# A change to a kernel

A Trainium2 kernel in raw Bass. Each change is traced through the code before it is run; then its result is given, and at the end why.

## The inputs

From the reference program:

~~~python
D_MODEL = 1024
BATCH = 1
SEQ = 1024
DEPTH = 1
DEC_BATCH = 8
DEC_SEQ = 1
PAST_LEN = 2048
PAGE_SIZE = 128
HEAD_DIM = 64
N_Q_HEADS = 8
N_KV_HEADS = 2
GQA_GROUP = N_Q_HEADS // N_KV_HEADS
ATTN_WIDTH = N_Q_HEADS * HEAD_DIM
KV_WIDTH = N_KV_HEADS * HEAD_DIM
WINDOW = 128
ROT_DIM = HEAD_DIM // 4
ROPE_THETA = 500000.0
N_REC_HEADS = 4
REC_DK = 128
REC_DV = 128
REC_WIDTH = N_REC_HEADS * REC_DK
REC_VWIDTH = N_REC_HEADS * REC_DV
REC_CHUNK = 64
MIX_WIDTH = ATTN_WIDTH + REC_VWIDTH
IN_SIZES = (ATTN_WIDTH, KV_WIDTH, KV_WIDTH, REC_WIDTH, REC_WIDTH, REC_VWIDTH, REC_VWIDTH)
IN_WIDTH = sum(IN_SIZES)
SPLIT_POINTS = tuple(int(s) for s in np.cumsum(IN_SIZES)[:-1])
D_FF = -(-8 * D_MODEL // (3 * 256)) * 256
EPS = 1e-6
kernel_name = 'hymba_swa_sink_hgrn2_decode_step'
F32 = jnp.float32
_drawn_inputs = setup_inputs
def setup_inputs(seed: int = 0) -> dict:
    key = jax.random.key(seed)
    ks = jax.random.split(key, 20)
    w_keep = min(WINDOW, PAST_LEN)
    nrm = jax.random.normal
    return {
        'x_prompt': nrm(ks[0], (BATCH, SEQ, D_MODEL), F32),
        'x_sample': nrm(ks[1], (DEC_BATCH, DEC_SEQ, D_MODEL), F32),
        'cache_k_win': nrm(ks[2], (DEPTH, DEC_BATCH, w_keep, N_KV_HEADS, HEAD_DIM), F32),
        'cache_v_win': nrm(ks[3], (DEPTH, DEC_BATCH, w_keep, N_KV_HEADS, HEAD_DIM), F32),
        'state_hgrn': 0.5 * nrm(ks[4], (DEPTH, DEC_BATCH, N_REC_HEADS, REC_DK, REC_DV), F32),
        'w_in': nrm(ks[5], (DEPTH, D_MODEL, IN_WIDTH), F32) * D_MODEL ** -0.5,
        'w_out': nrm(ks[6], (DEPTH, MIX_WIDTH, D_MODEL), F32) * MIX_WIDTH ** -0.5,
        'w_gate': nrm(ks[7], (DEPTH, D_MODEL, D_FF), F32) * D_MODEL ** -0.5,
        'w_up': nrm(ks[8], (DEPTH, D_MODEL, D_FF), F32) * D_MODEL ** -0.5,
        'w_down': nrm(ks[9], (DEPTH, D_FF, D_MODEL), F32) * D_FF ** -0.5,
        'norm_pre_mix': 1.0 + 0.02 * nrm(ks[10], (DEPTH, D_MODEL), F32),
        'norm_post_mix': 1.0 + 0.02 * nrm(ks[11], (DEPTH, D_MODEL), F32),
        'norm_pre_ffn': 1.0 + 0.02 * nrm(ks[12], (DEPTH, D_MODEL), F32),
        'norm_post_ffn': 1.0 + 0.02 * nrm(ks[13], (DEPTH, D_MODEL), F32),
        'attn_sinks': nrm(ks[14], (DEPTH, N_Q_HEADS), F32),
        'rec_lb': 0.5 * nrm(ks[15], (DEPTH + 1, REC_WIDTH), F32),
        'rec_out_norm': 1.0 + 0.02 * nrm(ks[16], (DEPTH, N_REC_HEADS, REC_DV), F32),
    }
def setup_inputs(seed=0):
    import zlib
    import numpy as np
    out = dict(_drawn_inputs(seed))
    spreads = {}
    factors = {'norm_post_mix': 3.39,
     'norm_pre_ffn': 3.478,
     'norm_post_ffn': 4.751,
     'attn_sinks': 3.609,
     'rec_out_norm': 3.352}
    for name, (base, spread) in spreads.items():
        noise = np.random.default_rng([zlib.crc32(name.encode()), seed]).standard_normal(out[name].shape)
        drawn = base * np.exp(spread * noise) if base else spread * noise
        out[name] = __import__('jax').numpy.asarray(drawn.astype(out[name].dtype))
    for name, factor in factors.items():
        out[name] = (out[name] * factor).astype(out[name].dtype)
    return out
~~~

## The kernel

This version passes the check below. Parts that the changes do not touch are left out, as marked.

~~~python
import math
import numpy as np
import concourse.bass as bass
from concourse import mybir
F32 = mybir.dt.float32
F32R = mybir.dt.float32r
U8 = mybir.dt.uint8
ALU = mybir.AluOpType
ACT = mybir.ActivationFunctionType
AX = mybir.AxisListType
P = 128
DM = 1024
SEQ, DECB = 1024, 8
ROWS = SEQ + DECB
KT = DM // P
HD, NQ, NKV = 64, 8, 2
GRP = NQ // NKV
WIN = 128
NREC, RD = 4, 128
DFF = 2816
FT = DFF // P
CH = 3
CW = ROWS // CH
NBLK = SEQ // P
RT = NBLK + 1
LEVELS = 7
# ... lines 27 to 31 left out
NEG = -1.0e30
# ... lines 33 to 35 left out
TILES = [("k", 0), ("v", 0)] + [("q", t) for t in range(4)]
# ... lines 37 to 39 left out
NIN = len(TILES)
NOUT = DM // P
N12 = NIN + NOUT
LEAD = 4
ORDER = [(n, c) for c in range(CH) for n in range(LEAD)] + [(n, c) for n in range(LEAD, NIN) for c in range(CH)]
UNITS = NIN * CH
LAST_UNIT = [max(u for u, (m, _) in enumerate(ORDER) if m == n) for n in range(NIN)]
NORM_ROWS = {0: (0, 1, 2), 1: (3,), 2: (4,), 3: (5,), 4: (6,), 5: (7,), 6: (8,)}
TICKS = 2 * UNITS
AT0 = 16
# ... lines 50 to 61 stand in the diff
    return (P * i, P if i < NBLK else DECB)
def shape_constants():
    ident = np.eye(P, dtype=np.float32)
    perm = np.zeros((P, P), np.float32)
    half = ROT // 2
    for b in range(0, P, HD):
        for d in range(half):
            perm[b + d + half, b + d] = -1.0
# ... lines 70 to 73 left out
    amask = np.where(band, 0.0, NEG).astype(np.float32)
# ... lines 75 to 80 left out
    cos, sin = np.ones((P, ROWS), np.float32), np.zeros((P, ROWS), np.float32)
# ... lines 82 to 85 left out
def build(nc, t_in, t_out):
# ... lines 87 to 96 left out
    mix, o = at("mix", [P, KT, ROWS], F32, o)
# ... lines 98 to 100 left out
    ident, o = at("ident", [P, P], F32, o)
# ... lines 102 to 112 left out
    rnorm = small("rnorm", [P, NREC])
# ... lines 114 to 152 left out
    amask, o = at("amask", [P, 2 * WIN], F32, o)
# ... lines 154 to 163 left out
    cos, oo = at("cos", [P, ROWS], F32, at_krow)
    sin, oo = at("sin", [P, ROWS], F32, oo)
    perm, _ = at("perm", [P, P], F32, at_krow - 2 * 4096 - 4064)
    kwin, _ = at("kwin", [P, P], F32, at_krow - 2 * 4096)
    lmask32, _ = at("lmask32", [P, LEVELS, P], F32, at_krow - 4096)
# ... lines 169 to 173 left out
    xr0b, _ = at("xr0b", [P, DM], F32, at_prob)
    hr0b, _ = at("hr0b", [P, DM], F32, at_krow - 2 * 4096)
# ... lines 176 to 181 left out
    gb0, _ = at("gb0", [P, DM], F32, at_hq)
# ... lines 183 to 188 left out
    ib, _ = at("ib", [DECB, DECB, P], F32, region + 8256)
    orn = hk
# ... lines 191 to 201 left out
    xr, o = at("xr", [P, 2, DM], F32, o)
    tr, o = at("tr", [P, 2, DM], F32, o)
# ... lines 204 to 206 left out
    x2r, o = at("x2r", [P, 2, DM], F32, o)
    assert o <= end - 2 * 4096
    x2b, _ = at("x2b", [P, RT, DM], F32, base)
# ... lines 210 to 218 left out
    pair = [nc.alloc_psum_tensor(f"pair{i}", [P, 2, 512], F32) for i in range(4)]
    bank = [pair[i // 2][:, i % 2, :] for i in range(8)]
    J = [bank[0], bank[1]]
    BS, BP, BO, BR = bank[2], bank[3], bank[4], bank[5]
    BL = [bank[6], bank[7]]
    NB = [bank[2], bank[3], bank[6], bank[7]]
    sems = {}
    def sem(name):
        if name not in sems:
            sems[name] = nc.alloc_semaphore(name)
        return sems[name]
# ... lines 230 to 241 left out
    def cols(c):
        return slice(CW * c, CW * c + CW)
# ... lines 244 to 248 left out
    def weight_parts(n):
        dst = raw[:, n % 2]
# ... lines 251 to 274 left out
    def unit_index(kind, m, c):
        return ORDER.index((TILES.index((kind, m)), c))
    def split_at(tick):
        out = [n for n, t in ((4, 19), (5, 21), (NIN, 118), (NIN + 1, 121), (NIN + 2, 124), (NIN + 3, 126), (NIN + 4, 128),
                              (NIN + 5, 130)) if t == tick]
        if tick % 6 == 1 and 6 <= tick // 6 + 2 < NIN:
            out.append(tick // 6 + 2)
        return sorted(out)
# ... lines 283 to 296 stand in the diff
        if d % 2 == 0:
            for step, i in (("PT", d // 2 - 1), ("OT", d // 2 - 2), ("S", d // 2)):
                if 0 <= i < NITEM:
# ... lines 300 to 303 left out
    def recurrence_steps(tick):
        out = []
        for h in range(NREC):
            d = tick - (HG0 + HGS * h)
            if d in (-4, -1):
                out.append(("it" + "ab"[d == -1], h))
            if d == -1:
                out.append(("prep", h))
            if d == 0:
# ... lines 313 to 325 stand in the diff
        out = []
        if tick % 2 == 1 and (tick - 3) // 2 in ROPE_UNITS and tick >= 3:
            out.append(("rot", ROPE_UNITS.index((tick - 3) // 2)))
        out += [("vt", n) for n, t in enumerate((12, 22, 24)) if t == tick]
# ... lines 330 to 332 left out
    def sample_steps(tick):
# ... lines 334 to 336 left out
        for h in range(NREC):
            d = tick - (SR0 + SRS * h)
            out += [(s, h) for s, v in (("r_turn", 0), ("r_outer", 2), ("r_o", 4)) if d == v]
        d = tick - (SR0 + SRS * NREC)
        out += [(s,) for s, v in (("r_rows", 0), ("r_cols", 2)) if d == v]
        return out
    def y_added(i):
        by_vector = i in Y_VECTOR
# ... lines 345 to 350 stand in the diff
    @blk.sync
    def _(sp):
        def load_x(i):
            if i >= 3:
                sp.wait_ge(sem("h_rows"), i - 2)
            sp.dma_start(xr_first(i), x_rows(i)).then_inc(sem(f"x0_in{i % 3}"), 16)
        def load_weight(n):
            if n >= 2:
                sp.wait_ge(sem("w_split"), n - 1)
            for dst, src in weight_parts(n):
                sp.dma_start(dst, src).then_inc(sem(f"raw_in{n % 2}"), 16)
        load_x(0)
        sp.dma_start(gb0[:], gain("norm_pre_mix")).then_inc(sem("g_in"), 16)
        sp.dma_start(ident[:], t_in["c_ident"]).then_inc(sem("id_in"), 16)
# ... lines 365 to 375 stand in the diff
            sp.dma_start(lbl[:, l, :], t_in["rec_lb"][l].rearrange("(h p) -> p h", p=P), allow_slow_non_contiguous=True).then_inc(sem("const_in"), 16)
        sp.dma_start(rnorm[:], t_in["rec_out_norm"][0].rearrange("h v -> v h"), allow_slow_non_contiguous=True).then_inc(sem("const_in"), 16)
        for b in range(DECB):
            sp.dma_start(sinkc[NQ * b:NQ * b + NQ, :], t_in["attn_sinks"].rearrange("o h -> h o"), allow_slow_non_contiguous=True).then_inc(sem("const_in"), 16)
        for i in range(6, RT):
            load_x(i)
        stores = 0
        for tick in range(TICKS):
# ... lines 384 to 391 left out
            if tick == AT0 + 2 * NITEM + 5:
                sp.wait_ge(sem("at_out"), NITEM)
                sp.wait_ge(sem("kw_out"), 1)
                for dst, cache, new in ((ks, "cache_k_win", kn_s), (vs, "cache_v_win", vrow[:, NBLK, :])):
                    sp.dma_start(dst[0:P - 1, :, :], t_in[cache][0, :, 1:WIN].rearrange("b w n d -> w b (n d)"))\
                      .then_inc(sem("win_in"), 16)
                    for b in range(DECB):
                        sp.dma_start(dst[P - 1:P, b, :], new[b:b + 1, :]).then_inc(sem("win_in"), 16)
            if tick == SA0:
                sp.wait_ge(sem("win_in"), WIN_LOADS)
                for src, dst in ((ks, "k_s"), (vs, "v_s")):
                    sp.dma_start(t_out[dst][0].rearrange("b w n d -> w b (n d)"), src[:]).then_inc(sem("stored"), 16)
            for step in sample_steps(tick + 1):
                if step[0] == "r_turn":
# ... lines 406 to 411 left out
                    sp.dma_start(st[:], t_in["state_hgrn"][0, :, h].rearrange("b k v -> k b v")).then_inc(sem("st_in"), 16)
# ... lines 413 to 449 left out
        for i in range(RT):
# ... lines 451 to 458 left out
            sp.wait_ge(sem("x2"), i + 1)
            r, w = rows_of(i)
            sp.dma_start(x2d[r:r + w, :], x2r[0:w, i % 2, :]).then_inc(sem(f"x2_out{i % 2}"), 16)
# ... lines 462 to 473 left out
        sp.wait_ge(sem("up_mm"), 6 * GROUPS)
# ... lines 475 to 477 left out
        sp.dma_start(x2b[0:DECB, NBLK, :], x2d[SEQ:ROWS, :]).then_inc(sem("x2_back1"), 16)
        for i in range(RT):
            sp.wait_ge(*y_added(i))
            sp.dma_start(y_rows(i), x2b[0:rows_of(i)[1], i, :]).then_inc(sem("y_out"), 16)
        sp.wait_ge(sem("y_out"), 16 * RT)
    @blk.gpsimd
    def _(pool):
        def weight_lo(n, slot=None):
            hi, lo = w_tiles(n) if slot is None else (w_hi[:, slot], w_lo[:, slot])
            pool.wait_ge(sem("w_hi_done"), n + 1)
            pool.tensor_tensor(lo, raw[:, (n if slot is None else slot) % 2], hi.bitcast(F32), ALU.subtract)\
                .then_inc(sem("w_split"), 1)
# ... lines 490 to 493 left out
        pool.wait_ge(sem("const_in"), NCONST)
        pool.tensor_copy(lmask[:], lmask32[:]).then_inc(sem("lmask_done"), 1)
        for tick in range(TICKS):
            for step in recurrence_steps(tick):
                if step[0] == "prep":
# ... lines 499 to 502 left out
                    for n in range(1, LEVELS + 1):
                        src = r_f[:, 0:SEQ] if n == 1 else g_level(n - 1)
                        if n > 1:
                            pool.wait_ge(sem("g_prod"), LEVELS * h + n - 1)
                        v = src.rearrange("p (b e) -> p b e", e=2)
# ... lines 508 to 515 stand in the diff
                .then_inc(sem("h_lo_done"), 1)
        def down_lo_tile(g, j):
            pool.wait_ge(sem("d_hi_done"), 2 * g + j + 1)
            pool.tensor_tensor(d_lo[:, j, :], draw[:, j, :], d_hi[:, j, :].bitcast(F32), ALU.subtract)\
# ... lines 520 to 535 stand in the diff
            if slot in DOWN_SLOTS:
                down_lo_tile(0, DOWN_SLOTS.index(slot))
        def down_lo(g):
# ... lines 539 to 555 left out
        for i in range(RT):
            if i not in Y_VECTOR:
# ... lines 558 to 560 left out
                pool.tensor_tensor(x2b[0:w, i, :], ty[0:w, i % 4, :], x2b[0:w, i, :], ALU.add).then_inc(sem("y_pool"), 1)
    @blk.scalar
    def _(act):
        def copy(out, in_):
            return act.activation(out, in_, ACT.Copy)
        def weight_hi(n, slot=None, count=None, used=None):
            hi = w_tiles(n)[0] if slot is None else w_hi[:, slot]
            part = (n if slot is None else slot) % 2
            act.wait_ge(sem(f"raw_in{part}"), raw_count[n] if count is None else count)
            if used is not None:
                act.wait_ge(sem(used[0]), used[1])
            elif NIN + 2 <= n < NIN + 6:
                act.wait_ge(sem("o_mm"), NREC)
                act.wait_ge(sem("s_os"), NREC)
                act.wait_ge(sem("st_out"), 16 * NREC)
                act.wait_ge(sem("stp_out"), 16 * NREC)
            elif n >= N12:
                act.wait_ge(sem("unit"), UNITS + 2 * NOUT + (0, 1, 6, 7)[n - N12] + 1)
            elif n >= NIN + 6:
                act.wait_ge(sem("unit"), LAST_UNIT[n - 8] + 1)
            elif n >= 4:
                act.wait_ge(sem("unit"), LAST_UNIT[n - 4] + 1)
            copy(hi, raw[:, part]).then_inc(sem("w_hi_done"), 1)
# ... lines 584 to 586 left out
        def squares(i):
            r, w = rows_of(i)
            act.wait_ge(sem(f"x0_in{i % 3}"), 16 * (i // 3 + 1))
            if i >= 3:
                act.wait_ge(sem("n_tr"), 2 * (i - 2))
            act.activation(hr_first(i), xr_first(i), ACT.Square, accum_out=ss[0:w, 0, i:i + 1]).then_inc(sem("n_ss"), 1)
            root(std[0:w, 0, i:i + 1], ss[0:w, 0, i:i + 1], 1.0 / DM, "n_ss", i + 1).then_inc(sem("n_std"), 1)
        def high(i, tr_sem, hi_sem, banks):
            r, w = rows_of(i)
            for kk in range(2):
                q = 2 * i + kk
                act.wait_ge(sem(tr_sem), q + 1)
                copy(act_hi[:, 4 * kk:4 * kk + 4, r:r + w],
                     banks[q % len(banks)].rearrange("p (k r) -> p k r", k=4)[:, :, 0:w]).then_inc(sem(hi_sem), 1)
# ... lines 601 to 604 left out
        def unit_read(u):
            kind, m, c = unit_of(u)
            act.wait_ge(sem("unit"), u + 1)
            src = J[u % 2][:, 0:CW]
            if kind == "k":
                copy(kraw[:, cols(c)], src).then_inc(sem("unit_act"), 1)
            elif kind == "v":
                copy(vt[:, cols(c)], src).then_inc(sem("unit_act"), 1)
            elif kind == "q":
                copy(mix[:, m, cols(c)], src).then_inc(sem("unit_act"), 1)
            elif kind == "ri":
# ... lines 616 to 620 left out
                copy(r_i[:, cols(c)], src).then_inc(sem("unit_act"), 1)
            else:
# ... lines 623 to 625 left out
                act.activation(th[:, s % 2, :], src, ACT.Tanh, scale=0.5).then_inc(sem("unit_act"), 1)
        def mix_high(c):
            act.wait_ge(sem("at_out"), NITEM)
            act.wait_ge(sem("s_mixed"), 1)
            copy(act_hi[:, 0:4, cols(c)], mix[:, 0:4, cols(c)]).then_inc(sem("mix_hi"), 1)
            act.wait_ge(sem("th_read"), units_before(SILU, UNITS - CH + c + 1))
            if c == CH - 1:
                act.wait_ge(sem("mix_done"), 1)
# ... lines 634 to 642 stand in the diff
                act.wait_ge(sem("lb_in"), 1)
                act.activation(lbt[:, 2:4, :], lbt[:, 0:2, :], ACT.Exp).then_inc(sem("lb_exp"), 1)
            for n in split_at(tick):
                weight_hi(n)
            for step in rot_steps(tick):
                if step[0] == "vt":
                    act.wait_ge(sem("v_turned"), step[1] + 1)
                    b0, n = V_GROUPS[step[1]]
                    if n == 4:
                        copy(vrow[:, b0:b0 + 4, :], BR.rearrange("p (b d) -> p b d", b=4)).then_inc(sem("v_rows"), 1)
                    else:
                        copy(vrow[0:DECB, b0, :], BR[0:DECB, 0:P]).then_inc(sem("v_rows"), 1)
                if step[0] == "kw":
                    act.wait_ge(sem("kw_mm"), 1)
                    copy(kn_s[:, :], BR[0:DECB, P:2 * P])
                    copy(kwin[:], BR[:, 0:P]).then_inc(sem("kw_out"), 1)
            for step, i in attention_steps(tick):
# ... lines 660 to 677 left out
                elif step == "OT":
                    act.wait_ge(sem("at_ot"), i + 1)
                    copy(mix[:, t, P * j:P * j + P], BO[:, P:2 * P]).then_inc(sem("at_out"), 1)
            for step in recurrence_steps(tick):
                h = step[1]
                if step[0] in ("ita", "itb"):
# ... lines 684 to 687 left out
                    copy(irow[:, 4 * a:4 * a + 4, :], BR.rearrange("p (b d) -> p b d", b=4)).then_inc(sem("i_rows"), 1)
                if step[0] in ("kta", "ktb"):
                    a = step[0] == "ktb"
                    act.wait_ge(sem("k_turned"), 2 * h + a + 1)
                    copy(krow[:, 4 * a:4 * a + 4, :], BR.rearrange("p (b d) -> p b d", b=4)).then_inc(sem("k_rows"), 1)
# ... lines 693 to 723 left out
                    act.activation(px[0:n, :], BP[0:n, 0:P], ACT.Square, accum_out=sst[0:n, 5:6]).then_inc(sem("so_ss"), 1)
                    root(sst[0:n, 6:7], sst[0:n, 5:6], 1.0 / (4 * RD), "so_ss", 1).then_inc(sem("so_std"), 1)
            if tick % 2:
# ... lines 727 to 734 stand in the diff
                act.wait_ge(sem("hf_done"), q - 1)
            act.activation(sg[:, e, :], bank[e][:, 0:CW], ACT.Silu).then_inc(sem("gate_done"), 1)
        def hidden_hi(q, j, c, e):
            act.wait_ge(sem("hf_done"), q + 1)
            copy(h_hi[:, j, cols(c)], hf[:, e, :]).then_inc(sem("h_hi_done"), 1)
        for slot in range(SLOTS):
            for step, i in row_steps(slot):
# ... lines 742 to 749 left out
                if step == "mid":
                    act.wait_ge(sem("x2"), i + 1)
# ... lines 752 to 754 left out
                if step == "in":
                    high(i, "h2_tr", "h2_hi", bank[6:8])
            if slot < 24:
                m, c = slot % NOUT, slot // NOUT
                u = UNITS + slot
# ... lines 760 to 766 stand in the diff
                if slot % 2 == 0:
                    gate(q, q % 2, q < 2)
                else:
                    hidden_hi(q, q % 2, q // 2, q % 2)
            if slot in DOWN_SLOTS:
                j = DOWN_SLOTS.index(slot)
                act.wait_ge(sem("h2_rows"), RT)
# ... lines 774 to 809 left out
    def _(pe):
# ... lines 811 to 827 left out
        def take_br(sem_name, value):
            nonlocal br_free
            if br_free is not None:
                pe.wait_ge(sem(br_free[0]), br_free[1])
            br_free = (sem_name, value)
        bl_free = None
        def take_bl(sem_name, value):
            nonlocal bl_free
            if bl_free is not None:
                pe.wait_ge(sem(bl_free[0]), bl_free[1])
            bl_free = (sem_name, value)
        for tick in range(TICKS):
            u, half = tick // 2, tick % 2
            n, c = ORDER[u]
            if half == 0:
# ... lines 843 to 845 left out
                if u < LEAD * CH:
                    pe.wait_ge(sem("n_lo"), 2 * min(RT, chunk_of_rows(c)))
# ... lines 848 to 852 left out
            mm = products(J[u % 2][:, 0:CW], w_tiles(n), c, 4 * half, 4 * half + 4)
            if half:
                mm.then_inc(sem("unit"), 1)
            for step in rot_steps(tick):
# ... lines 857 to 863 stand in the diff
                    src = kraw[:, cols(c)] if kind == "k" else mix[:, m, cols(c)]
                    take_br("rot_read", r + 1)
                    pe.matmul(BR[:, 0:CW], perm[:], src, start=True, stop=True).then_inc(sem("rot_mm"), 1)
                if step[0] == "vt":
                    b0, nb = V_GROUPS[step[1]]
                    pe.wait_ge(sem("unit_act"), unit_index("v", 0, 1 if step[1] == 0 else 2) + 1)
                    take_br("v_rows", step[1] + 1)
# ... lines 871 to 874 left out
                if step[0] == "kw":
                    pe.wait_ge(sem("rope"), ROPE_UNITS.index(unit_index("k", 0, 2)) + 1)
# ... lines 877 to 881 left out
            for step, i in attention_steps(tick):
                t, j, e = i // NBLK, i % NBLK, i % 2
                kbs = (1,) if j == 0 else (0, 1)
                if step == "S":
                    c = (P * (j + 1) - 1) // CW
                    pe.wait_ge(sem("rope"), 1 + max(ROPE_UNITS.index(unit_index(*x, c)) for x in (("k", 0), ("q", t))))
                    if i == 0:
                        pe.wait_ge(sem("n_lo"), 2 * RT)
# ... lines 890 to 892 left out
                    if j == 0:
                        pe.matmul(out[:, :, WIN:], mix[:, t, 0:P], kt2[:, :, 0:P], start=True, stop=True).then_inc(sem("at_s"), 1)
# ... lines 895 to 918 left out
            for step in recurrence_steps(tick):
# ... lines 920 to 958 left out
                if step[0] == "u":
# ... lines 960 to 962 left out
                    for c in range(NBLK):
                        mm = pe.matmul(BL[c // 4][:, P * (c % 4):P * (c % 4) + P], krow[:, c, :], irow[:, c, :], start=True, stop=True)
                    mm.then_inc(sem("u_mm"), 1)
                if step[0] == "o":
                    take_bl("o_norm", h + 1)
                    for c in range(NBLK):
                        out = BL[c // 4][:, P * (c % 4):P * (c % 4) + P]
                        mm = pe.matmul(out, ast[:, c, :], irow[:, c, :], start=True, stop=(c == 0))
# ... lines 971 to 984 stand in the diff
                    pe.wait_ge(sem("at_out"), NITEM)
                    for a, b in ((0, BS), (1, BP)):
                        for c in range(4):
                            mm = pe.transpose(b[:, P * c:P * c + P], ks[:, 4 * a + c, :], ident[:])
# ... lines 989 to 995 left out
                if step[0] == "s_turn":
                    pe.wait_ge(sem("s_scored"), 1)
                    pe.transpose(BP[0:DECB * NQ, 0:P], stx[:], ident[:]).then_inc(sem("s_turn"), 1)
                if step[0] == "s_back":
                    pe.wait_ge(sem("s_prob"), 1)
                    pe.transpose(BP[:, 0:DECB * NQ], px[:], ident[0:DECB * NQ, 0:DECB * NQ]).then_inc(sem("s_back"), 1)
# ... lines 1002 to 1028 left out
                if step[0] == "r_rows":
                    pe.wait_ge(sem("s_os"), NREC)
                    pe.transpose(BP[0:NREC * DECB, 0:P], o_s[:].rearrange("p h b -> p (h b)"), ident[:]).then_inc(sem("so_turned"), 1)
                if step[0] == "r_cols":
                    n = NREC * DECB
                    pe.wait_ge(sem("so_norm"), 1)
                    pe.transpose(BP[:, 0:n], px[0:n, :], ident[0:n, 0:n]).then_inc(sem("so_cols"), 1)
# ... lines 1036 to 1040 left out
        for slot in range(SLOTS):
            for step, i in row_steps(slot):
                if step == "out":
                    pe.wait_ge(sem("unit_act"), UNITS + NOUT * min(CH, (P * i + rows_of(i)[1] - 1) // CW + 1))
                    if i:
                        pe.wait_ge(sem("p_t"), i)
                    cols_to_rows(i, pair[2], "p_tr")
                if step == "in":
                    pe.wait_ge(sem("h2_rows"), i + 1)
                    rows_to_cols(tr[0:rows_of(i)[1], i % 2, :], i, bank[6:8], "h2_tr", "h2_lo")
            if slot < 24:
# ... lines 1052 to 1060 left out
                products(J[u % 2][:, 0:CW], w_tiles(n), c, 0, KT).then_inc(sem("unit"), 1)
            else:
# ... lines 1063 to 1066 left out
                if c == 0:
                    pe.wait_ge(sem("w_split"), N12 + 2 * j + k + 1)
# ... lines 1069 to 1073 left out
                products(bank[2 * k + q % 2][:, 0:CW], (w_hi[:, s4], w_lo[:, s4]), c, 0, KT).then_inc(sem(("gate_mm", "up_mm")[k]), 1)
        def up(g):
            for j in range(2):
                for c in range(CH):
                    q = 6 * g + 3 * j + c
                    e = (3 * j + c) % 2
                    for k in range(2):
                        if c == 0:
                            pe.wait_ge(sem("w_split"), 4 * g + (N12 + 2 * j + k + 1))
                        pe.wait_ge(sem(("gate_done", "hf_done")[k]), q - 1)
                        s4 = (N12 + 2 * j + k) % 4
                        products(bank[2 * k + e][:, 0:CW], (w_hi[:, s4], w_lo[:, s4]), c, 0, KT)\
# ... lines 1086 to 1107 stand in the diff
        down(0, True, False)
        with pe.Fori(1, GROUPS - 1) as g:
            up(g)
            down(g, False, False)
        up(GROUPS - 1)
        down(GROUPS - 1, False, True)
        for i in range(len(LAST_ROWS), RT):
            last_rows(i)
    @blk.vector
    def _(dve):
# ... lines 1118 to 1123 left out
        def norm_rows(i):
# ... lines 1125 to 1129 left out
            dve.scalar_tensor_tensor(out=hr_first(i), in0=xr_first(i), scalar=rstd[0:w, 0, i:i + 1],
                                     in1=gb0[0:w, :], op0=ALU.mult, op1=ALU.mult).then_inc(sem("h_rows"), 1)
        def low(i, hi_sem, lo_sem, banks):
            r, w = rows_of(i)
            for kk in range(2):
                q = 2 * i + kk
                dve.wait_ge(sem(hi_sem), q + 1)
                dve.tensor_tensor(act_lo[:, 4 * kk:4 * kk + 4, r:r + w],
                                  banks[q % len(banks)].rearrange("p (k r) -> p k r", k=4)[:, :, 0:w],
                                  act_hi[:, 4 * kk:4 * kk + 4, r:r + w].bitcast(F32), ALU.subtract).then_inc(sem(lo_sem), 1)
# ... lines 1140 to 1145 stand in the diff
            then(dve.tensor_scalar(nsink[:], sink[:], -1.0, None, ALU.mult))
            dve.wait_ge(sem("lb_exp"), 1)
            then(dve.tensor_tensor(lbt[:, 5, :], lbt[:, 2, :], lbt[:, 3, :], ALU.add))
            then(dve.reciprocal(lbt[:, 6, :], lbt[:, 5, :]))
            then(dve.tensor_tensor(lbt[:, 4, :], lbt[:, 2, :], lbt[:, 6, :], ALU.mult))
            then(dve.tensor_scalar(lbt[:, 5, :], lbt[:, 4, :], -0.5, 0.5, ALU.mult, ALU.add))
            then(dve.tensor_tensor(lbt[:, 6, :], lbt[:, 4, :], lbt[:, 5, :], ALU.add))
        f_scale, f_shift = lbt[:, 5, :], lbt[:, 6, :]
# ... lines 1154 to 1160 stand in the diff
            then(dve.tensor_tensor(x, x, cos[:, cols(c)], ALU.mult))
            ins = dve.tensor_tensor(tmp, BR[:, 0:CW], sin[:, cols(c)], ALU.mult)
            ins.then_inc(sem("rot_read"), 1)
            dve.wait_ge(sem("rot_read"), r + 1)
            if kind == "q":
                dve.tensor_tensor(x, x, tmp, ALU.add).then_inc(sem("rope"), 1)
            else:
# ... lines 1168 to 1170 left out
                dve.tensor_tensor(kt2[HD:P, 1, cols(c)], kraw[HD:P, cols(c)], tmp[HD:P, :], ALU.add).then_inc(sem("rope"), 1)
        sm_rope = hk
        def unit_read(u):
            kind, m, c = unit_of(u)
            src = J[u % 2][:, 0:CW]
            if kind == "ri":
                if c == CH - 1:
                    dve.wait_ge(sem("unit_act"), u + 1)
                    dve.tensor_copy(i_s[:, m, :], r_i[:, SEQ:ROWS]).then_inc(sem("s_saved"), 1)
# ... lines 1180 to 1183 left out
            if kind == "rf":
                if m and c == 0:
                    dve.wait_ge(sem("g_prod"), LEVELS * (m - 1) + 1)
                dve.tensor_scalar(r_f[:, cols(c)], th[:, s % 2, :], f_scale[:, m:m + 1], f_shift[:, m:m + 1],
                                  ALU.mult, ALU.add).then_inc(sem("th_read"), 1)
                dve.wait_ge(sem("th_read"), s + 1)
                if c == CH - 1:
                    dve.tensor_copy(f_s[:, m, :], r_f[:, SEQ:ROWS]).then_inc(sem("f_done"), 1)
                    dve.tensor_scalar(k_s[:, m, :], r_f[:, SEQ:ROWS], -1.0, 1.0, ALU.mult, ALU.add).then_inc(sem("ks_saved"), 1)
            elif kind == "rq":
                if m and c == 0:
                    dve.wait_ge(sem("diag_mm"), m)
                dve.scalar_tensor_tensor(out=r_q[:, cols(c)], in0=th[:, s % 2, :], scalar=1.0, in1=src,
                                         op0=ALU.add, op1=ALU.mult).then_inc(sem("th_read"), 1)
# ... lines 1198 to 1200 left out
            else:
                w = CW if c < CH - 1 else CW - DECB
                dve.scalar_tensor_tensor(out=th[:, s % 2, :], in0=th[:, s % 2, :], scalar=1.0, in1=src,
                                         op0=ALU.add, op1=ALU.mult).then_inc(sem("g_gate"), 1)
                dve.wait_ge(sem("g_gate"), units_before(("rg",), u) + 1)
                dve.wait_ge(sem("o_cols"), 2 * (m + 1))
                dst = mix[:, 4 + m, CW * c:CW * c + w]
                if c == CH - 1:
                    then(dve.tensor_copy(g_s[:, m, :], th[:, s % 2, w:CW]))
                dve.tensor_tensor(dst, dst, th[:, s % 2, 0:w], ALU.mult).then_inc(sem("th_read"), 1)
        def decay(h, n):
# ... lines 1212 to 1219 left out
            dve.tensor_tensor(qv[:, :, 1, :], qv[:, :, 1, :], bc(gv[:, :, 0].unsqueeze(2), [P, nb, hs]), ALU.mult)
            dve.tensor_tensor(kv[:, :, 0, :], kv[:, :, 0, :], bc(gv[:, :, 1].unsqueeze(2), [P, nb, hs]), ALU.mult)\
                .then_inc(sem("hq_step"), 1)
        def mix_low(c):
            for kk in range(2):
                dve.wait_ge(sem("mix_hi"), 2 * c + kk + 1)
                dve.tensor_tensor(act_lo[:, 4 * kk:4 * kk + 4, cols(c)], mix[:, 4 * kk:4 * kk + 4, cols(c)],
# ... lines 1227 to 1235 stand in the diff
                if step[0] == "rot":
                    rope(step[1])
            for step, i in attention_steps(tick):
                t, j, e = i // NBLK, i % NBLK, i % 2
                k0 = WIN if j == 0 else 0
                if step == "S":
# ... lines 1242 to 1250 left out
                    dve.tensor_tensor(tsum[:, e, :], sink[:, t:t + GRP + 1:GRP], negm[:, e, :], ALU.add).then_inc(sem("at_max"), 1)
# ... lines 1252 to 1255 left out
                elif step == "PV":
# ... lines 1257 to 1259 left out
                    dve.tensor_tensor(orow[:], BO[:, 0:P].rearrange("p (g d) -> p g d", g=2),
                                      bc(rden[:, e, :].unsqueeze(2), [P, 2, HD]), ALU.mult).then_inc(sem("at_or"), 1)
            for step in recurrence_steps(tick):
                h = step[1]
                if step[0] == "prep":
                    dve.wait_ge(sem("f_done"), h + 1)
                    if h:
                        dve.wait_ge(sem("o_turned"), 2 * h)
                    dve.tensor_tensor(hq[:], r_q[:, 0:SEQ], r_f[:, 0:SEQ], ALU.mult)
                    dve.tensor_scalar(hk[:], r_f[:, 0:SEQ], -1.0, 1.0, ALU.mult, ALU.add).then_inc(sem("hq_prep"), 1)
# ... lines 1270 to 1280 left out
                if step[0] == "level":
# ... lines 1282 to 1289 left out
                    dve.copy_predicated(av[:, :, :, 1, :], bc(mv.unsqueeze(1), [P, NBLK, nb, hs]),
                                        BL[n % 2].rearrange("p (c b s) -> p c b s", c=NBLK, s=hs)).then_inc(sem("level_read"), 1)
# ... lines 1292 to 1307 left out
                if step[0] == "o":
                    dve.wait_ge(sem("o_std"), h + 1)
                    then(dve.reciprocal(orstd[:], ostd[:]))
                    then(dve.tensor_scalar(orstd[:], orstd[:], 0.25, None, ALU.mult))
                    for a in range(2):
                        ins = dve.tensor_tensor(orn[:, 4 * P * a:4 * P * a + 4 * P].rearrange("p (b t) -> p b t", b=4),
# ... lines 1314 to 1324 stand in the diff
                    dve.wait_ge(sem("qp_zero"), 1)
                    dve.wait_ge(sem("at_out"), NITEM)
                    for g in range(NKV):
                        ins = dve.tensor_copy(qp[HD * g:HD * g + HD, :, GRP * g:GRP * g + GRP].rearrange("p b t -> p t b"),
                                              mix[HD * g:HD * g + HD, 0:GRP, SEQ:ROWS])
                    ins.then_inc(sem("qp_done"), 1)
                if step[0] == "s_turn":
# ... lines 1332 to 1335 left out
                    dve.tensor_tensor(sst[0:n, 2:3], sinkc[:, 0:1], sst[0:n, 1:2], ALU.add).then_inc(sem("s_max"), 1)
# ... lines 1337 to 1339 left out
                    dve.tensor_scalar(px[:], px[:], sst[0:n, 4:5], None, ALU.mult).then_inc(sem("s_prob"), 1)
# ... lines 1341 to 1346 left out
                if step[0] == "r_turn":
# ... lines 1348 to 1353 left out
                    dve.tensor_tensor(ib[:], bc(ki[:, 1, :].unsqueeze(1), [DECB, DECB, P]),
                                      bc(ident[0:DECB, 0:DECB].unsqueeze(2), [DECB, DECB, P]), ALU.mult).then_inc(sem("s_ib"), 1)
                if step[0] == "r_outer":
                    h = step[1]
                    dve.wait_ge(sem("s_outer"), h + 1)
                    for a, b in ((0, BS), (1, BO)):
                        dve.tensor_tensor(st[:, 4 * a:4 * a + 4, :], st[:, 4 * a:4 * a + 4, :], b.rearrange("p (b d) -> p b d", b=4),
                                          ALU.add).then_inc(sem("s_state"), 1)
# ... lines 1362 to 1365 left out
                if step[0] == "r_rows":
# ... lines 1367 to 1369 left out
                    dve.tensor_scalar(px[0:n, :], BP[0:n, 0:P], sst[0:n, 7:8], 0.25, ALU.mult, ALU.mult).then_inc(sem("so_norm"), 1)
# ... lines 1371 to 1375 left out
            if tick % 2:
                unit_read(tick // 2)
                c = tick // 2 - (UNITS - CH)
                if c == CH - 1:
                    dve.tensor_tensor(mix[:, 4:8, SEQ:ROWS], o_s[:], g_s[:], ALU.mult).then_inc(sem("mix_done"), 1)
                if c >= 0:
                    mix_low(c)
        def hidden(q, e, first=False):
            dve.wait_ge(sem("up_mm"), q + 1)
            dve.wait_ge(sem("gate_done"), q + 1)
            if not first:
                dve.wait_ge(sem("h_lo_done"), q - 1)
            dve.tensor_tensor(hf[:, e, :], bank[2 + e][:, 0:CW], sg[:, e, :], ALU.mult).then_inc(sem("hf_done"), 1)
        for slot in range(SLOTS):
            for step, i in row_steps(slot):
                r, w = rows_of(i)
                if step == "out":
                    dve.wait_ge(sem("p_std"), i + 1)
                    then(dve.reciprocal(rstd[0:w, 0, i:i + 1], std[0:w, 0, i:i + 1]))
                    if i == 0:
                        dve.wait_ge(sem("g_in"), 48)
# ... lines 1397 to 1402 stand in the diff
                    dve.scalar_tensor_tensor(out=tr[0:w, i % 2, :], in0=x2r[0:w, i % 2, :], scalar=rstd[0:w, 1, i:i + 1],
                                             in1=gb2[0:w, :], op0=ALU.mult, op1=ALU.mult).then_inc(sem("h2_rows"), 1)
                if step == "in":
                    low(i, "h2_hi", "h2_lo", bank[6:8])
# ... lines 1407 to 1409 left out
        def last_rows(i):
            r, w = rows_of(i)
            dve.wait_ge(sem("y_std"), i + 1)
            then(dve.reciprocal(rstd[0:w, 1, i:i + 1], std[0:w, 1, i:i + 1]))
            if i == 0:
                dve.wait_ge(sem("g_in"), 64)
            dve.scalar_tensor_tensor(out=ty[0:w, i % 4, :].rearrange("p (a b) -> p a b", a=2), in0=pair[i % 2][0:w, :, :],
                                     scalar=rstd[0:w, 1, i:i + 1], in1=gbl[0:w, :].rearrange("p (a b) -> p a b", a=2),
                                     op0=ALU.mult, op1=ALU.mult).then_inc(sem("y_t"), 1)
            if i in Y_VECTOR:
                dve.wait_ge(sem("y_t"), i + 1)
                dve.wait_ge(*x2_back(i))
                dve.tensor_tensor(x2b[0:w, i, :], ty[0:w, i % 4, :], x2b[0:w, i, :], ALU.add).then_inc(sem("y_vector"), 1)
        def up(g):
            for j in range(2):
                for c in range(CH):
                    hidden(6 * g + (3 * j + c), (3 * j + c) % 2)
# ... lines 1427 to 1443 stand in the diff
            down(g)
        up(GROUPS - 1)
        down(GROUPS - 1, False, True)
        for i in range(len(LAST_ROWS), RT):
            last_rows(i)
# ... lines 1449 to 1452 left out
def kernel(**inputs):
# ... lines 1454 to 1458 left out
    t_in = {name: nc.dram_tensor(f"{name}_dram", a.shape, mybir.dt.from_np(a.dtype), kind="ExternalInput").ap()
# ... lines 1460 to 1464 left out
~~~

## The check

Each version is built for the chip and then run in the instruction-level simulator with its race detector on. The run must end, and the outputs must be finite and agree with the reference within bounds. A version can fail by a data race, a semaphore race, a deadlock, NaN or inf, wrong values, a read of memory that it has not written, or a refusal by the build. The simulator fills memory that was never written with NaN and refuses most reads of bytes that still belong to an earlier tile.

## Change 1, to the kernel above

~~~diff
--- before.py
+++ after.py
@@ -50,12 +50,15 @@
 NITEM = 4 * NBLK
 HG0, HGS = 55, 18
 SA0 = 88
-SR0, SRS = 98, 6
+SR0, SRS = 99, 6
 SLOTS = 24 + 12
 ROW_OUT = (9, 11, 17, 19, 21, 24, 25, 27, 29)
 ROW_IN = (12, 14, 20, 22, 24, 27, 28, 30, 32)
 DOWN_SLOTS = (33, 34)
-LAST_ROWS = [(1, 1), (1, 3), (2, 1), (2, 3), (2, 5)]
+CHUNKS = tuple((CW * c, CW) for c in range(CH))
+LAST_CHUNKS = ((0, CW), (CW, CW), (2 * CW, 7 * P - 2 * CW), (7 * P, ROWS - 7 * P))
+LAST_ROWS = [9, 11, 17, 19, 22, 25, 29]
+X2_VECTOR = (5, 8)
 Y_VECTOR = (6, 8)
 GROUPS = FT // 2
 def rows_of(i):
@@ -283,14 +286,14 @@
     def row_steps(slot):
         return ([("in", i) for i in range(RT) if ROW_IN[i] == slot] + [("mid", i) for i in range(RT) if ROW_OUT[i] + 1 == slot]
                 + [("out", i) for i in range(RT) if ROW_OUT[i] == slot])
-    def first_tiles(slot):
-        return [N12 + k for k, v in enumerate((19, 20, 23, 24)) if v == slot]
+    def slot_tiles(slot):
+        return [NIN + 6 + k for k, v in enumerate((1, 3, 19, 20, 23, 24)) if v == slot]
     def chunk_of_rows(c):
         return -(-CW * (c + 1) // P)
     SILU = ("rq", "rg", "rf")
     ROPE = ("k", "q")
     WIN_LOADS = 2 * (1 + DECB) * 16
-    NCONST = 8 * 16 + DECB * 16 + 16
+    NCONST = 5 * 16 + DECB * 16 + 16
     def attention_steps(tick):
         d = tick - AT0
         out = []
@@ -313,13 +316,13 @@
                 out.append(("diag", h))
             if 1 <= d <= LEVELS:
                 out.append(("level", h, d - 1))
-            out += [(s, h) for s, v in (("kta", 9), ("ktb", 10), ("u", 11), ("o", 13), ("ota", 15), ("otb", 16)) if d == v]
+            out += [(s, h) for s, v in (("kta", 9), ("ktb", 10), ("u", 11), ("o", 13), ("ot", 16)) if d == v]
         return out
     def br_uses():
         out = []
         for tick in range(TICKS):
             out += rot_steps(tick)
-            out += [("br", s) for s in recurrence_steps(tick) if s[0] in ("ita", "itb", "kta", "ktb", "ota", "otb")]
+            out += [("br", s) for s in recurrence_steps(tick) if s[0] in ("ita", "itb", "kta", "ktb")]
         return out
     ROPE_UNITS = [u for u in range(UNITS) if unit_of(u)[0] in ROPE]
     def rot_steps(tick):
@@ -345,6 +348,14 @@
         return sem("y_vector" if by_vector else "y_pool"), sum((k in Y_VECTOR) == by_vector for k in range(i + 1))
     def x2_back(i):
         return (sem("x2_back0"), 16) if i < 4 else (sem("x2_back1"), 32)
+    def add_x(eng, i):
+        w = rows_of(i)[1]
+        eng.wait_ge(sem("p_t"), i + 1)
+        eng.wait_ge(sem(f"x_in{i % 2}"), 16 * (i // 2 + 1))
+        if i >= 2:
+            eng.wait_ge(sem(f"x2_out{i % 2}"), 16 * (i // 2))
+            eng.wait_ge(sem("h2_rows"), i - 1)
+        eng.tensor_tensor(x2r[0:w, i % 2, :], tr[0:w, i % 2, :], xr[0:w, i % 2, :], ALU.add).then_inc(sem("x2"), 1)
     V_GROUPS = [(0, 4), (4, 4), (8, 1)]
     block = nc.Block()
     blk = block.__enter__()
@@ -365,11 +376,15 @@
         load_x(1)
         load_x(2)
         load_weight(0)
-        for i in range(3, 6):
-            load_x(i)
-            load_weight(i - 2)
-        for dst, src in ((perm[:], t_in["c_perm"]), (amask[:], t_in["c_amask"]), (lmask32[:], t_in["c_lmask"]),
-                         (cos[:], t_in["c_cos"]), (sin[:], t_in["c_sin"]),
+        load_x(3)
+        load_weight(1)
+        load_x(4)
+        for dst, src in ((perm[:], t_in["c_perm"]), (cos[:], t_in["c_cos"]), (sin[:], t_in["c_sin"])):
+            sp.dma_start(dst, src).then_inc(sem("rot_in"), 16)
+        load_weight(2)
+        load_x(5)
+        load_weight(3)
+        for dst, src in ((amask[:], t_in["c_amask"]), (lmask32[:], t_in["c_lmask"]),
                          (sink[:], t_in["attn_sinks"].partition_broadcast(P).rearrange("p o h -> p (o h)"))):
             sp.dma_start(dst, src).then_inc(sem("const_in"), 16)
         for l in range(2):
@@ -508,8 +523,6 @@
                         pool.tensor_tensor(g_level(n), v[:, :, 0], v[:, :, 1], ALU.mult).then_inc(sem("g_prod"), 1)
             for n in split_at(tick):
                 weight_lo(n)
-        for n in range(NIN + 6, N12):
-            weight_lo(n)
         def hidden_lo(q, j, c, e):
             pool.wait_ge(sem("h_hi_done"), q + 1)
             pool.tensor_tensor(h_lo[:, j, cols(c)], hf[:, e, :], h_hi[:, j, cols(c)].bitcast(F32), ALU.subtract)\
@@ -520,16 +533,10 @@
                 .then_inc(sem("d_split"), 1)
         for slot in range(SLOTS):
             for step, i in row_steps(slot):
-                if step == "out":
-                    r, w = rows_of(i)
-                    pool.wait_ge(sem("p_t"), i + 1)
-                    pool.wait_ge(sem(f"x_in{i % 2}"), 16 * (i // 2 + 1))
-                    if i >= 2:
-                        pool.wait_ge(sem(f"x2_out{i % 2}"), 16 * (i // 2))
-                        pool.wait_ge(sem("h2_rows"), i - 1)
-                    pool.tensor_tensor(x2r[0:w, i % 2, :], tr[0:w, i % 2, :], xr[0:w, i % 2, :], ALU.add).then_inc(sem("x2"), 1)
-            for n in first_tiles(slot):
-                weight_lo(n, n % 4)
+                if step == "out" and i not in X2_VECTOR:
+                    add_x(pool, i)
+            for n in slot_tiles(slot):
+                weight_lo(n)
             if slot >= 24 and slot % 2:
                 q = (slot - 24) // 2
                 hidden_lo(q, q % 2, q // 2, q % 2)
@@ -634,9 +641,12 @@
             copy(act_hi[:, 4:8, cols(c)], mix[:, 4:8, cols(c)]).then_inc(sem("mix_hi"), 1)
         for tick in range(TICKS):
             for i in NORM_ROWS.get(tick // 2, ()) if tick % 2 == 0 else ():
+                if i == 2:
+                    high(i, "n_tr", "n_hi", NB)
                 if 2 <= i + 1 < RT:
                     squares(i + 1)
-                high(i, "n_tr", "n_hi", NB)
+                if i != 2:
+                    high(i, "n_tr", "n_hi", NB)
                 if 1 <= i <= LEAD:
                     weight_hi(i - 1)
             if tick == AT0:
@@ -727,8 +737,6 @@
                 unit_read(tick // 2)
                 if tick // 2 >= UNITS - CH:
                     mix_high(tick // 2 - (UNITS - CH))
-        for n in range(NIN + 6, N12):
-            weight_hi(n)
         def gate(q, e, first=False):
             act.wait_ge(sem("gate_mm"), q + 1)
             if not first:
@@ -760,7 +768,7 @@
                 act.wait_ge(sem("unit"), u + 1)
                 act.wait_ge(sem("mix_lo"), 2 * c + 2)
                 copy(mix[:, m, cols(c)], J[u % 2][:, 0:CW]).then_inc(sem("unit_act"), 1)
-            for n in first_tiles(slot):
+            for n in slot_tiles(slot):
                 weight_hi(n)
             if slot >= 24:
                 q = (slot - 24) // 2
@@ -857,7 +865,7 @@
                 if step[0] == "rot":
                     r = step[1]
                     if r == 0:
-                        pe.wait_ge(sem("const_in"), NCONST - 0)
+                        pe.wait_ge(sem("rot_in"), 48)
                     v = ROPE_UNITS[r]
                     kind, m, c = unit_of(v)
                     pe.wait_ge(sem("unit_act"), v + 1)
@@ -971,14 +979,13 @@
                         if c:
                             mm = pe.matmul(out, hq[:, P * c:P * c + P], states[:, c, :], start=False, stop=True)
                     mm.then_inc(sem("o_mm"), 1)
-                if step[0] in ("ota", "otb"):
-                    a = step[0] == "otb"
-                    pe.wait_ge(sem("o_norm"), h + 1)
-                    take_br("o_cols", 2 * h + a + 1)
-                    for b in range(4):
-                        c = 4 * a + b
-                        mm = pe.transpose(BR[:, P * b:P * b + P], orn[:, P * c:P * c + P], ident[:])
-                    mm.then_inc(sem("o_turned"), 1)
+                if step[0] == "ot":
+                    take_bl("o_cols", 2 * h + 2)
+                    for a in range(2):
+                        for b in range(4):
+                            c = 4 * a + b
+                            mm = pe.transpose(BL[a][:, P * b:P * b + P], orn[:, P * c:P * c + P], ident[:])
+                        mm.then_inc(sem("o_turned"), 1)
             for step in sample_steps(tick):
                 if step[0] == "ks_t":
                     pe.wait_ge(sem("win_in"), WIN_LOADS)
@@ -1086,22 +1093,22 @@
                             .then_inc(sem(("gate_mm", "up_mm")[k]), 1)
         def down(g, first, last):
             pe.wait_ge(sem("d_split"), 2 * g + 2)
-            for c in range(CH):
-                pe.wait_ge(sem("h_lo_done"), 2 * c + 2 if first else 6 * g + (4 + c))
+            for c, (c0, cw) in enumerate(LAST_CHUNKS if last else CHUNKS):
+                pe.wait_ge(sem("h_lo_done"), 2 * c + 2 if first else 6 * g + (4 + min(c, CH - 1)))
                 for m in range(KT):
                     v = KT * c + m
                     if not (first and v < 4):
                         pe.wait_ge(sem("acc_done"), 24 * g + (v - 3))
                     for j in range(2):
                         for s, (a, b) in enumerate(((d_hi, h_hi), (d_hi, h_lo), (d_lo, h_hi))):
-                            mm = pe.matmul(bank[4 + v % 4][:, 0:CW], a[:, j, P * m:P * m + P], b[:, j, cols(c)],
+                            mm = pe.matmul(bank[4 + v % 4][:, 0:cw], a[:, j, P * m:P * m + P], b[:, j, c0:c0 + cw],
                                            start=(j == 0 and s == 0), stop=(j == 1 and s == 2))
                     mm.then_inc(sem("down_mm"), 1)
-                    if last and (c, m) in LAST_ROWS:
-                        last_rows(LAST_ROWS.index((c, m)))
+                    if last and v in LAST_ROWS:
+                        last_rows(LAST_ROWS.index(v))
         def last_rows(i):
             r, w = rows_of(i)
-            pe.wait_ge(sem("acc_done"), 24 * (GROUPS - 1) + KT * ((r + w - 1) // CW + 1))
+            pe.wait_ge(sem("acc_done"), 24 * (GROUPS - 1) + KT * (1 + max(c for c, (c0, _) in enumerate(LAST_CHUNKS) if c0 < r + w)))
             if i >= 2:
                 pe.wait_ge(sem("y_t"), i - 1)
             cols_to_rows(i, pair[i % 2], "y_tr")
@@ -1140,6 +1147,7 @@
         norm_rows(0)
         norm_rows(1)
         def lower_bound():
+            dve.wait_ge(sem("const_in"), NCONST)
             then(dve.tensor_tensor(lbt[:, 4, :], lbl[:, 0, :], lbl[:, 1, :], ALU.max))
             dve.tensor_tensor(lbt[:, 0, :], lbl[:, 0, :], lbt[:, 4, :], ALU.subtract)
             dve.tensor_tensor(lbt[:, 1, :], lbl[:, 1, :], lbt[:, 4, :], ALU.subtract).then_inc(sem("lb_in"), 1)
@@ -1154,7 +1162,7 @@
         def rope(r):
             kind, m, c = unit_of(ROPE_UNITS[r])
             if r == 0:
-                dve.wait_ge(sem("const_in"), NCONST)
+                dve.wait_ge(sem("rot_in"), 48)
             dve.wait_ge(sem("rot_mm"), r + 1)
             x = kraw[:, cols(c)] if kind == "k" else mix[:, m, cols(c)]
             tmp = sm_rope[:, 0:CW]
@@ -1227,9 +1235,12 @@
                                   act_hi[:, 4 * kk:4 * kk + 4, cols(c)].bitcast(F32), ALU.subtract).then_inc(sem("mix_lo"), 1)
         for tick in range(TICKS):
             for i in NORM_ROWS.get(tick // 2, ()) if tick % 2 == 0 else ():
+                if i == 2:
+                    low(i, "n_hi", "n_lo", NB)
                 if 2 <= i + 1 < RT:
                     norm_rows(i + 1)
-                low(i, "n_hi", "n_lo", NB)
+                if i != 2:
+                    low(i, "n_hi", "n_lo", NB)
             if tick == AT0:
                 lower_bound()
             for step in rot_steps(tick):
@@ -1314,11 +1325,11 @@
                                                 BL[a].rearrange("p (b t) -> p b t", b=4),
                                                 bc(orstd[:, 4 * a:4 * a + 4].unsqueeze(2), [P, 4, P]), ALU.mult)
                     ins.then_inc(sem("o_norm"), 1)
-                if step[0] in ("ota", "otb"):
-                    a = step[0] == "otb"
-                    dve.wait_ge(sem("o_turned"), 2 * h + a + 1)
-                    dve.tensor_scalar(mix[:, 4 + h, 4 * P * a:4 * P * a + 4 * P], BR, rnorm[:, h:h + 1], None, ALU.mult)\
-                        .then_inc(sem("o_cols"), 1)
+                if step[0] == "ot":
+                    for a in range(2):
+                        dve.wait_ge(sem("o_turned"), 2 * h + a + 1)
+                        dve.tensor_scalar(mix[:, 4 + h, 4 * P * a:4 * P * a + 4 * P], BL[a], rnorm[:, h:h + 1], None, ALU.mult)\
+                            .then_inc(sem("o_cols"), 1)
             for step in sample_steps(tick):
                 n = DECB * NQ
                 if step[0] == "ks_t":
@@ -1397,6 +1408,8 @@
                     dve.scalar_tensor_tensor(out=tr[0:w, i % 2, :].rearrange("p (a b) -> p a b", a=2), in0=pair[2][0:w, :, :],
                                              scalar=rstd[0:w, 0, i:i + 1], in1=gbl[0:w, :].rearrange("p (a b) -> p a b", a=2),
                                              op0=ALU.mult, op1=ALU.mult).then_inc(sem("p_t"), 1)
+                    if i in X2_VECTOR:
+                        add_x(dve, i)
                 if step == "mid":
                     dve.wait_ge(sem("q_std"), i + 1)
                     then(dve.reciprocal(rstd[0:w, 1, i:i + 1], std[0:w, 1, i:i + 1]))
@@ -1427,17 +1440,17 @@
         def down(g, first=False, last=False):
             if not first:
                 dve.wait_ge(sem("acc_done"), 24 * g)
-            for c in range(CH):
+            for c, (c0, cw) in enumerate(LAST_CHUNKS if last else CHUNKS):
                 for m in range(KT):
                     v = KT * c + m
                     dve.wait_ge(sem("down_mm"), 24 * g + (v + 1))
-                    src = bank[4 + v % 4][:, 0:CW]
+                    src, acc = bank[4 + v % 4][:, 0:cw], mix[:, m, c0:c0 + cw]
                     if first:
-                        dve.tensor_copy(mix[:, m, cols(c)], src).then_inc(sem("acc_done"), 1)
+                        dve.tensor_copy(acc, src).then_inc(sem("acc_done"), 1)
                     else:
-                        dve.tensor_tensor(mix[:, m, cols(c)], mix[:, m, cols(c)], src, ALU.add).then_inc(sem("acc_done"), 1)
-                    if last and (c, m - 2) in LAST_ROWS:
-                        last_rows(LAST_ROWS.index((c, m - 2)))
+                        dve.tensor_tensor(acc, acc, src, ALU.add).then_inc(sem("acc_done"), 1)
+                    if last and v - 2 in LAST_ROWS:
+                        last_rows(LAST_ROWS.index(v - 2))
         down(0, True)
         with dve.Fori(1, GROUPS - 1) as g:
             up(g)
~~~

### Trace

1. The diff in order.
   - `SR0` goes 98→99. `CHUNKS`, `LAST_CHUNKS`, a new `LAST_ROWS` and `X2_VECTOR` appear.
   - `first_tiles` becomes `slot_tiles` and adds tiles 28 and 29 at slots 1 and 3. `NCONST` drops three DMAs.
   - `ota/otb` become one `ot`, moved from BR to BL.
   - `add_x` is shared by Pool and Vector (sem `x2`).
   - SP loads perm, cos and sin earlier, on `rot_in`.
   - Pool and ACT lose their loops for tiles 28 and 29, and Pool's slot argument goes.
   - ACT and DVE swap the order for norm row 2.
   - PE and DVE wait on `rot_in`, and `lower_bound` waits on `const_in`.
   - The last `down` runs four chunks over banks 4 to 7, `acc_done`, `down_mm` and `mix`.

2. Constants. `const_in` now counts amask, lmask32 and sink (3), lbl (2), rnorm (1) and sinkc (8), which is 14·16 = 224. `NCONST` = 80+128+16 = 224. `rot_in` gets 3·16 = 48. Both match.
   Does DVE read a `const_in` constant before waiting? rope r=0 (tick 3) reads cos and sin, under `rot_in`. sink, lbl and amask are read from tick 16, after `lower_bound` in that tick, and rnorm is read later still. Pool keeps its own wait. PE reads perm under `rot_in`. Closed.

3. Could the earlier cos/sin/perm loads hit live bytes? They now follow `load_x(4)` (`h_rows`≥2) instead of `load_x(5)` (≥3). hr0b spans at_krow-8192 to -4096, perm starts at at_krow-12256, and cos and sin start at at_krow. lmask32 and kwin did not move earlier. The x semaphores rotate by `i % 3`, and the old loads also ran while rows 3 to 8 remained to be normalised, so a rotating buffer cannot lie there. Part of the layout is left out.

4. SP order: x3, w1, x4 (`h_rows`≥2), rot, w2 (`w_split`≥1), x5 (`h_rows`≥3), w3 (`w_split`≥2). Is this circular with the row 2 swap? ACT runs `high(0)`, `squares(2)`, `high(1)`, `weight_hi(0)`, `high(2)`, `squares(3)`, `weight_hi(1)`. DVE runs `low(0)`, `norm_rows(2)`, `low(1)`, `low(2)`, `norm_rows(3)`. `high(2)` needs PE's transposes of row 2, which need `h_rows` 3, and that is issued before `low(1)`. `norm_rows(3)` needs `squares(3)`, which waits on x3 and `n_tr`≥2. PE's chunk 0 needs `n_lo` = 6, reached by `low(2)`. `squares(4)` needs x4, issued after `h_rows` 2. No cycle.

5. `ot`, head h at d=16. PE's `o` left `bl_free=("o_norm", h+1)`, so `take_bl("o_cols", 2*h+2)` waits for `o_norm` h+1. By then DVE has read BL and written orn. PE fills BL[0] and increments `o_turned` to 2h+1, then fills BL[1] and increments to 2h+2. DVE reads BL[0] after 2h+1 while PE writes BL[1], which is another bank. The Trainium skill's PSUM page makes collisions a matter of bank × quadrant, so this is clean.
   Could the next head overwrite BL early? Its `diag` runs at d=0 (old d=18) and its levels start at d=1 (old d=19). They rest on DVE's hq/hk prep at old d=17, which follows both `o_cols` operations in DVE order. `prep` also waits `o_turned`≥2h before it overwrites orn. Head 3 runs `ot` at 109+16=125. The rg units wait `o_cols`≥2(m+1), and the full count was reached at d=16 before as well.

6. BR and BL at the phase change. BR's last ACT reader is now `k_rows` of head 3 (tick 119). pair[2] is first written at slot 9 after `unit_act` UNITS+8, later in ACT order. BL's last reader is DVE at tick 125. Banks 6 and 7 are next written at slot 12 after `h2_rows`, a later DVE increment. Ordered.

7. `SR0`=99. r_turn falls at 99, 105, 111 and 117, the last r_o at 121, r_rows at 123 and r_cols at 125. ACT's tile 24 at tick 124 waits `s_os` 4, `o_mm` 4 and `st_out`. r_o at 121 and o at 122 come before it. `mix_done` needs o_s at tick 131. SP's state store lines are left out, but the visible dependencies only move one tick and stay before 124.

8. `slot_tiles`: 28→1, 29→3, 30..33→19, 20, 23, 24. NIN=22, so slots 6 and 7 use tiles 28 and 29, split before then in queue order. Load 30 needs `w_split` 29, reached at slot 1. ACT always wrote `w_tiles(n)` while Pool read `w_hi[:, n%4]`, so those hi names agreed. The reuse waits (tile 22→30 is slot 2, 28→32 is slot 0) agree with n%4 too. `raw[n%2]` is the same half, since 4 is even.

9. `add_x` on DVE for i=5 and 8. Is `x2` incremented by two unordered engines?
   - Pool's i=4 is awaited by ACT (`x2`≥5) before `q_std` 5. DVE waits for that in mid 4 at slot 22, before out 5 at slot 24.
   - Pool's i=6 waits `p_t`≥7, which DVE issues at slot 25 after mid 5. Mid 5 depends on `x2`≥6.
   - For i=8 at slot 29, DVE has passed mid 7 at slot 28 (`x2`≥8).

   Every pair is ordered.
   Self waits: i=5 needs `h2_rows`≥4, made by mid 3, and i=8 needs 7, made by mid 6 at slot 26. `x2_out1`≥32 for i=5 needs the stores of rows 1 and 3. `x2_out0`≥64 for i=8 needs rows 0, 2, 4 and 6. All are available. The `p_t` wait orders the read of tr.

10. Last `down`. The chunks are 344, 344, 208 and 136, sum 1032, all under 512 columns. v runs 0 to 31, `down_mm` and `acc_done` both reach 240+32=272, and the bank wait v-3 covers v-4. The `h_lo_done` waits are 64, 65, 66, 66 against a total of 66.
    PE row waits: rows 0–1 need 248, rows 2–4 need 256, rows 5–6 need 264 (row 6 ends at 896, not above c0=896), and rows 7–8 need 272.
    Placement: row 0 at v=9, row 2 at 17 (needs v≤15), row 5 at 25 (needs v≤23). Row 6 at 29 needs `y_t` 5.

11. Is there a cycle with DVE's rows, which come two tiles later? DVE rows 0 to 6 follow v=11, 13, 19, 21, 24, 27 and 31. At PE v=22 row 4 needs `y_t` 3, which is row 2 after v=19. At v=25 row 5 needs 4, which is row 3 after v=21. At v=29 row 6 needs 5, which is row 4 after v=24. PE has issued those tiles already. Rows 7 and 8 remain for the tail on both engines.
    Banks 0 to 3 at row 0: `acc_done` 248 means DVE finished `up`, including gate 65.

12. No fault was found. The riskiest new access is DVE's shared increment of `x2`, closed by the mid step's `dve.wait_ge(sem("q_std"), i + 1)` and Pool's `p_t` wait. The second is the `ot` write to BL, closed by the `take_bl` chain. The remaining doubt is the omitted layout and SP lines. The forecast is a pass.

Verdict before the run: it passes the check (chance of passing: 84 in 100).

### Result

The version passed the check.

## Why change 1 passed

A near version deadlocked:

~~~text
DeadlockException: Deadlock detected!
simulate(): machine quiescent with 21 timeline(s) still parked — deadlock:
  Core 0: DVE waits for an instruction of its own.
  The program has branches, so an instruction said to be still to come may never run.
  Core 0: DVE is stuck at I-9248 (EventSemaphore, just before kernel.py:1435): y_t (Sem149) is 6 and must be >= 7. DVE I-9253 (TensorScalarPtr, kernel.py:1429) would add 1, but comes 3 instructions after this wait, on the same engine; 1 more instruction would add to it.
  Core 0: ACT is stuck at I-1964 (EventSemaphore, just before kernel.py:814): y_tr (Sem204) is
~~~

From that version to this one:

~~~diff
--- before.py
+++ after.py
@@ -58,5 +58,5 @@
 CHUNKS = tuple((CW * c, CW) for c in range(CH))
 LAST_CHUNKS = ((0, CW), (CW, CW), (2 * CW, 7 * P - 2 * CW), (7 * P, ROWS - 7 * P))
-LAST_ROWS = [(1, 1), (1, 3), (2, 1), (2, 3), (2, 6), (3, 1), (3, 5)]
+LAST_ROWS = [9, 11, 17, 19, 22, 25, 29]
 X2_VECTOR = (5, 8)
 Y_VECTOR = (6, 8)
@@ -1105,6 +1105,6 @@
                                            start=(j == 0 and s == 0), stop=(j == 1 and s == 2))
                     mm.then_inc(sem("down_mm"), 1)
-                    if last and (c, m) in LAST_ROWS:
-                        last_rows(LAST_ROWS.index((c, m)))
+                    if last and v in LAST_ROWS:
+                        last_rows(LAST_ROWS.index(v))
         def last_rows(i):
             r, w = rows_of(i)
@@ -1450,6 +1450,6 @@
                     else:
                         dve.tensor_tensor(acc, acc, src, ALU.add).then_inc(sem("acc_done"), 1)
-                    if last and (c, m - 2) in LAST_ROWS:
-                        last_rows(LAST_ROWS.index((c, m - 2)))
+                    if last and v - 2 in LAST_ROWS:
+                        last_rows(LAST_ROWS.index(v - 2))
         down(0, True)
         with dve.Fori(1, GROUPS - 1) as g:
~~~

The easiest place to break is the pairing of output rows with the last `down`. PE runs `last_rows(i)` at `v in LAST_ROWS`. DVE must run the same rows two tiles later, across chunk borders. The flat test `v - 2 in LAST_ROWS` does this: row 4 is at PE v=22 and DVE v=24, which is chunk 3, m=0.

The near version tested `(c, m - 2) in LAST_ROWS`. For row 4 that means `(2, 6)`, so m=8, while `for m in range(KT)` ends at 7. PE and DVE then disagree: DVE never runs row 4. Its rows 0, 1, 2, 3, 5 and 6 give `y_t` six increments. Row 6 is in `Y_VECTOR`, so it waits `y_t` >= i + 1 = 7. Only rows 7 and 8 could still add, and both come later on DVE itself. That is the message: `y_t` is 6, must be >= 7, and DVE waits for an instruction of its own.

The deciding rule comes from the code: every index in `LAST_ROWS` must be reachable on both engines, since the tail loops start at `len(LAST_ROWS)`. With flat values 9 to 29, v - 2 stays reachable below v=32.

The other shared place, `x2`, holds because the `q_std` waits of mid 4 and mid 7 put Pool's increments ahead of DVE's for rows 5 and 8, and Pool's `p_t` wait puts DVE's row 5 increment ahead of Pool's row 6.

On a chip. No chip run of this version is shown, and a pass in the simulator leaves that open.

The trace in hindsight. The forecast was right. Step 11 decided it: it lists DVE rows 0 to 6 after v=11, 13, 19, 21, 24, 27 and 31, which includes row 4 at v=24, across the chunk border where the near version failed. Step 12 ranked the shared `x2` increment as the riskiest access, while the near run broke at the row pairing that step 11 had already closed.

Steps 3 and 7 rested on left-out lines: the xr layout and SP's state stores. Step 8 inferred the `w_tiles` slots without its body. The pass settles these doubts for the simulator only.

To carry over. When two engines run the same steps from one list of (chunk, tile) pairs and one of them lags by a fixed offset, check every entry whose offset crosses the inner loop's end, and count the shared semaphore with any skipped step left out.
